# A change to a kernel

A Trainium2 kernel in raw Bass. Each change is traced through the code before it is run; then its result is given, and at the end why.

## The inputs

From the reference program:

~~~python
D_MODEL = 1024
BATCH = 1
SEQ = 512
DEPTH = 2
CHUNK = 64
Q_BLOCK = 128
N_A_LAYERS = DEPTH // 2
N_B_LAYERS = DEPTH - N_A_LAYERS
RWKV_HEAD = 64
RWKV_HEADS = D_MODEL // RWKV_HEAD
DECAY_LORA = 64
ICLR_LORA = 64
GATE_LORA = 160
LNX_EPS = 64e-5
MLA_HEADS = 16
QK_NOPE = 64
QK_ROPE = 32
V_HEAD = 64
Q_LORA = 384
KV_LORA = 256
ROPE_THETA = 10000.0
NEG_INF = -1e30
D_FF = 2816
CONV_W = 3
NORM_EPS = 1e-6
DEPTH_2 = 1
POOL_WIDTH = 512
POOL_WINDOWS = (2, 4, 8, 16)
N_POOL_GROUPS = len(POOL_WINDOWS)
POOL_GROUP = POOL_WIDTH // N_POOL_GROUPS
N_Q_HEADS = 8
N_KV_HEADS = 2
HEAD_DIM = 64
Q_GROUP = N_Q_HEADS // N_KV_HEADS
Q_WIDTH = N_Q_HEADS * HEAD_DIM
KV_WIDTH = N_KV_HEADS * HEAD_DIM
WINDOW = 128
BLOCK = 128
N_BRANCHES = 2
IN_WIDTH = POOL_WIDTH + Q_WIDTH + 2 * KV_WIDTH + N_BRANCHES * D_MODEL
D_FF_2 = ((8 * D_MODEL + 3 * 256 - 1) // (3 * 256)) * 256
EPS = 1e-6
_drawn_inputs = setup_inputs
def setup_inputs(seed=0):
    out = dict(first_inputs(seed))
    for name, value in second_inputs(seed + 1).items():
        if name != "x":
            out[name + "_2"] = value
    return out
def setup_inputs(seed=0):
    import zlib
    import numpy as np
    out = dict(_drawn_inputs(seed))
    spreads = {}
    factors = {'ffn_conv_b': 6.281,
     'a_w1': 8.0,
     'a_w2': 8.0,
     'norm_mix_2': 4.552,
     'pool_scale_2': 5.578,
     'sink_2': 64.0,
     'norm_ffn_2': 2.993}
    for name, (base, spread) in spreads.items():
        noise = np.random.default_rng([zlib.crc32(name.encode()), seed]).standard_normal(out[name].shape)
        drawn = base * np.exp(spread * noise) if base else spread * noise
        out[name] = __import__('jax').numpy.asarray(drawn.astype(out[name].dtype))
    for name, factor in factors.items():
        out[name] = (out[name] * factor).astype(out[name].dtype)
    return out
~~~

## The kernel

This version passes the check below. Parts that the changes do not touch are left out, as marked.

~~~python
from contextlib import ExitStack
import numpy as np
import concourse.bass as bass
from concourse import mybir
F32 = mybir.dt.float32
F32R = mybir.dt.float32r
ALU = mybir.AluOpType
ACT = mybir.ActivationFunctionType
AX = mybir.AxisListType
P = 128
T = 512
D = 1024
DT = D // P
TT = T // P
HEAD = 64
CHUNK = 64
NCH = T // CHUNK
# ... lines 18 to 20 left out
SLOTS = 4
# ... lines 22 to 25 left out
MLA_HEADS = 16
PAIRS = MLA_HEADS // 2
NOPE, ROPE = 64, 32
# ... lines 29 to 32 left out
PAD = 8
# ... lines 34 to 36 left out
    at, out = 0, {}
# ... lines 38 to 82 left out
ORDER = [p[0] for p in PHASES]
UNITS = {p[0]: p[1] for p in PHASES}
KS = {p[0]: p[2] for p in PHASES}
BY_SLOT = ("attn",)
STRAIGHT = ("r", "kl", "w_o", "in", "vt", "heads", "gpool", "bpool")
FENCES = ("kl",)
FLAT = [(name, u) for name in ORDER for u in range(UNITS[name])]
# ... lines 90 to 97 left out
START = starts()
FOLLOWS = dict(zip(ORDER, ORDER[1:] + ["end"]))
NORM_AT = {}
_first = 0
for _i, (_name, _n) in enumerate([("n_mix", 8), ("n_wo", 8), ("n_f0", 8), ("n_f0out", 8), ("n_mla", 8), ("n_ckv", 2),
# ... lines 103 to 106 left out
SUMMED = ("n_wo", "n_f0out", "n_ow", "n_f1out", "n_f2", "n_final")
ON_POOL = 6
SQ_USED_AT, _first = {}, 0
for _name, (_, _, _n) in NORM_AT.items():
    SQ_USED_AT[_name] = _first
    _first += 0 if _name in SUMMED else _n - 1
NORMED_AT, _first = {}, 0
# ... lines 114 to 120 stand in the diff
    _first += 0 if _name in LATE_NORM else _n
RESID_AT = {"w_o": 0, "f0": 8, "o_w": 16, "f1": 24}
HIDDEN_AT = {"f0": 0, "f1": FT, "f2": 2 * FT}
MIXES = {"r": (0, 0, "b"), "k": (1, 1, "a"), "w1": (2, 3, "b"), "a1": (3, 4, "b"), "g1": (4, 5, "b")}
V_MIX = 2
def tiles_of(name, i, r):
# ... lines 127 to 135 left out
    at = [f for f, (w, _) in enumerate(FILL2) if w == v][-1 if last else 0]
# ... lines 137 to 144 left out
def over_units(eng, name, body, ahead=None, peel=0, wide=False):
    n, first = UNITS[name], START[name]
    def one(i, r):
        if ahead is not None and wide and isinstance(i, int) and i == 0:
            for u in FIRST_AHEAD[r]:
                ahead_of(ahead, FLAT.index((name, u)))
        elif ahead is not None:
            v = r + LEAD
            ahead(name, i + v // SLOTS, v % SLOTS, first[v % SLOTS] + i + v // SLOTS)
        body(i, r, first[r] + i)
    main = 0 if name in STRAIGHT else max(n - (LEAD if ahead is not None else 0), 0) // SLOTS
    for i in range(peel):
        for r in range(SLOTS):
            one(i, r)
    if main > 1:
        with eng.Fori(peel, main) as i:
            for r in range(SLOTS):
                one(i, r)
    elif main == 1:
        for r in range(SLOTS):
            one(0, r)
    for u in range(SLOTS * main, n):
        if ahead is not None and wide and u < SLOTS:
            for later in FIRST_AHEAD[u]:
                ahead_of(ahead, FLAT.index((name, later)))
        elif ahead is not None:
            g = FLAT.index((name, u)) + LEAD
            if g < len(FLAT) and (FLAT[g][0] == name or name not in FENCES):
                ahead_of(ahead, g)
        body(u // SLOTS, u % SLOTS, first[u % SLOTS] + u // SLOTS)
def ahead_of(ahead, g):
    name, u = FLAT[g]
    ahead(name, u // SLOTS, u % SLOTS, START[name][u % SLOTS] + u // SLOTS)
# ... lines 178 to 180 left out
def build(nc, dram, out_d):
    with ExitStack() as ctx:
# ... lines 183 to 187 left out
        def at(name, shape, offset, dt=F32):
            return nc.alloc_sbuf_tensor_at(name, list(shape), dt, offset=offset)
        ROW = T * 4
        X0, M0, A0, B0, R0, W0 = (place(n) for n in (8 * ROW, 8 * ROW + 32, 16 * ROW, 16 * ROW, 16 * ROW, 24 * ROW))
        x = at("x", [P, DT, T], X0)
        m = at("m", [P, DT, T], M0)
        opnd = {n: (at(f"{n}_hi", [P, DT, T], o, F32R), at(f"{n}_lo", [P, DT, T], o + 8 * ROW, F32R))
# ... lines 195 to 203 left out
        tmp = [at(f"tmp{i}", [P, T], place(ROW)) for i in range(2)]
# ... lines 205 to 207 left out
        std = at("std", [P, T], STD0)
        RSTD0 = place(ROW)
        rstd = at("rstd", [P, T], RSTD0)
# ... lines 211 to 220 left out
        def vec(name, j, rows=slice(0, P)):
            return column(vecs, VEC[name][0], j, rows)
        def tile(buf, j, lo=0, hi=T, rows=slice(0, P)):
# ... lines 224 to 240 left out
        def region(*spans):
            return {"free": [base + ROW * i for base, lo, hi in spans for i in range(lo, hi)], "half": None}
        prep_rows = region((A0, 0, 16))
        core_rows = region((W0, 4, 8), (W0, 12, 16), (W0, 20, 24))
        kept_rows = region((M0, 0, 8), (B0, 8, 16))
# ... lines 246 to 253 left out
        assert kept_rows["free"].pop(0) + ROW == kept_rows["free"].pop(0)
        b_nat, rb = brb[:, 0, :, :], tuple(brb[:, 1, :, p * HEAD:(p + 1) * HEAD] for p in range(2))
        v_nat, u_nat = (scratch(kept_rows, n, (P, TT, P)) for n in "v_nat u_nat".split())
        r_dec, v_s, trans, r_hat = (scratch(kept_rows, n) for n in "r_dec v_s trans r_hat".split())
        states, gain = (scratch(kept_rows, n, (P, NCH, HEAD)) for n in "states gain".split())
        y_t, y_dev, y_sq, y_std, y_rstd, y_n = (scratch(kept_rows, n) for n in "y_t y_dev y_sq y_std y_rstd y_n".split())
# ... lines 260 to 265 stand in the diff
        kf = [[at(f"kf{e}{p}", [P, T], R0 + (10 + 2 * e + p) * ROW) for p in range(2)] for e in range(2)]
        qf = [[at(f"qf{e}{p}", [P, T], (R0, B0)[e] + (14 + p) * ROW) for p in range(2)] for e in range(2)]
        v_all = [at(f"v_all{n}", [P, TT, T], M0 + 4 * n * ROW) for n in range(2)]
        prob = [at(f"prob{i}", [P, T], B0 + i * ROW) for i in range(4)]
        prob_t = [at(f"prob_t{p}", [P, TT, P], B0 + (4 + p) * ROW) for p in range(2)]
        o_tok = at("o_tok", [P, 8, HEAD], B0 + 6 * ROW)
        stat = at("stat", [P, 64], place(256))
        ends = at("ends", [P, NCH, 1], place(32))
        ZW = T + 2 * PAD
        R1 = R0 + 6 * ROW + 4 * ZW * 4
        q2, k2, v2 = at("q2", [P, 4, T], R0), at("k2", [P, T], R0 + 4 * ROW), at("v2", [P, T], R0 + 5 * ROW)
        z2 = at("z2", [P, 4, ZW], R0 + 6 * ROW)
        pool_w = at("pool_w", [P, 4, P], R1)
        win = [at(f"win{i}", [P, ZW], R1 + ROW + ZW * 4 * i) for i in range(2)]
        S2 = R1 + ROW + 2 * ZW * 4
        assert S2 + 3 * 1536 <= R0 + 16 * ROW
        s2 = [at(f"s2{i}", [P, 3 * P], o) for i, o in enumerate((S2, S2 + 1536, S2 + 3072, SQ0))]
        p2t = [at(f"p2t{p}", [P, 3, P], o) for p, o in enumerate((SQ0 + ROW, STD0))]
# ... lines 284 to 288 left out
        bank = [ctx.enter_context(nc.psum_tensor(f"bank{b}", [P, T], F32)) for b in range(8)]
        def signals(text):
            return [ctx.enter_context(nc.semaphore(n)) for n in text.split()]
        w_loaded, w_high, w_split, unit_done, bank_free = (
            [ctx.enter_context(nc.semaphore(f"{n}{s}")) for s in range(SLOTS)]
            for n in ("w_loaded", "w_high", "w_split", "unit_done", "bank_free"))
        (const_loaded, x_loaded, x_back, sq_ready, sq_used, sum_ready, std_ready, rstd_ready, omu_ready) = signals(
            "const_loaded x_loaded x_back sq_ready sq_used sum_ready std_ready rstd_ready omu_ready")
        (pool_summed,) = signals("pool_summed")
        (resid_tmp, x_ready, normed_tmp, normed_high, normed_low, h_ready, out_ready, out_stored) = signals(
            "resid_tmp x_ready normed_tmp normed_high normed_low h_ready out_ready out_stored")
# ... lines 300 to 335 left out
        def lora_bank(q):
            return 3 if q else 4
        def kl_evacuated(eng, u):
            eng.wait_ge(bank_free[u % SLOTS], START["kl"][u % SLOTS] + u // SLOTS + 1)
        def fixed_wait(eng):
            eng.wait_ge(const_loaded, 32)
# ... lines 342 to 350 stand in the diff
            return (t // 2 + 1) * P
        def pool_split(dve, g):
            dve.wait_ge(pool_high, g + 1)
            dve.tensor_tensor(yp[1][:, g, :], tmp[0][:, :], yp[0][:, g, :].bitcast(F32), ALU.subtract)\
                .then_inc(pool_low, 1)
        def width2(t):
# ... lines 357 to 365 left out
        def _(sp):
# ... lines 367 to 371 left out
            def load(name):
                def body(i, r, c):
                    n = tiles_of(name, i, r)
                    src = dram[f"{name}{r}"][bass.ds(i, 1)] if name in BY_SLOT else dram[name][bass.ds(SLOTS * i + r, 1)]
# ... lines 376 to 398 left out
            for r in range(2):
                sp.wait_ge(unit_done[r], START["kl"][r] + 3)
# ... lines 401 to 434 left out
        def _(pool):
            for j in range(DT):
                for lv in range(1, LEVELS + 1):
                    for p in range(2):
                        if lv == 1:
                            pool.wait_ge(masked, j * 8 + (SCORES.index((p, 0)) + 1))
# ... lines 441 to 452 left out
            for n, name in enumerate(SUMMED):
                i, first, _ = NORM_AT[name]
                for j in range(1, ON_POOL):
                    pool.wait_ge(sq_ready, first + j + 1)
# ... lines 457 to 464 left out
        def _(act):
            def high(name, i, r, c):
                n = tiles_of(name, i, r)
                act.wait_ge(w_loaded[r], (c + 1) * 16)
                act.wait_ge(unit_done[r], c)
                act.activation(w_hi[r][:, 0:n, :], raw[r][:, 0:n, :], ACT.Copy).then_inc(w_high[r], 1)
            def square(name, source, j):
                i, first, n = NORM_AT[name]
                if j >= 2 and name in SUMMED:
                    act.wait_ge(pool_summed, SUMMED.index(name) * (ON_POOL - 1) + max(j - 2, 1))
                elif j >= 2:
                    act.wait_ge(sq_used, SQ_USED_AT[name] + j - 1)
                act.activation(sq[(first + j) % 2][:, :], source(j), ACT.Square).then_inc(sq_ready, 1)
            def root_mean(name):
                i, first, n = NORM_AT[name]
                act.wait_ge(sum_ready, i + 1)
                if i:
                    act.wait_ge(rstd_ready, i)
                act.activation(std[:, :], bank[7][:, :], ACT.Sqrt, scale=1.0 / (n * P),
                               bias=const("eps")).then_inc(std_ready, 1)
            def norm(name, source, ready):
                for j in range(NORM_AT[name][2]):
                    ready(j)
                    square(name, source, j)
# ... lines 489 to 495 stand in the diff
                    ready(j)
                    gained(tag, j)
                    square(name, lambda j: x[:, j, :], j)
                root_mean(name)
            def square_units(phase, name, source, read=None, tag=None, then=None):
                def body(i, r, c):
                    if read is not None:
                        act.wait_ge(unit_done[r], c + 1)
                        read(i, r).then_inc(bank_free[r], 1)
                    act.wait_ge(bank_free[r], c + 1)
                    square(name, source, SLOTS * i + r)
                    if tag is not None:
                        gained(tag, SLOTS * i + r)
                over_units(act, phase, body, high)
                if then is not None:
                    ahead_of(high, FLAT.index((then, 0)) + 2)
                root_mean(name)
                if then is not None and UNITS[then] > WIDE + 1:
                    ahead_of(high, FLAT.index((then, 0)) + 3)
            def normed(name, dst):
                first, n = NORMED_AT[name]
                for j in range(n):
                    act.wait_ge(normed_tmp, SCALED_AT[name] + j + 1)
                    act.activation(dst[0][:, j, :], tmp[j % 2][:, :], ACT.Copy).then_inc(normed_high, 1)
            def x_updated(name):
                return lambda j: act.wait_ge(x_ready, RESID_AT[name] + j + 1)
            def mix_base_of(phase, j, par):
                act.activation(sq[par][:, :], tile(hp, j, 1, T + 1), ACT.Copy,
                               scale=column(omu, MIXES[phase][1] * DT, j)).then_inc(mix_base, 1)
            def mix_high_of(phase, j, par):
                q, _, dst = MIXES[phase]
                act.wait_ge(mix_tmp, j + (q * DT + 1))
                act.activation(tile(opnd[dst][0], j), tmp[par][:, :], ACT.Copy).then_inc(mix_high, 1)
# ... lines 529 to 540 left out
            def read_out(name, write, mix=None):
                def body(i, r, c):
                    act.wait_ge(unit_done[r], c + 1)
# ... lines 544 to 550 left out
            norm("n_mix", lambda j: x[:, j, :], lambda j: act.wait_ge(x_loaded, 16 * DT))
# ... lines 552 to 565 left out
            def read_kl(i, r, c):
                u = SLOTS * i + r
                act.wait_ge(unit_done[r], c + 1)
                if KL[u] == "k":
                    n = KL[:u].count("k")
                    act.activation(k_t[:, n, :], bank[r][:, :], ACT.Copy).then_inc(bank_free[r], 1)
                else:
                    rows, dst, kind = {3: (slice(0, 64), lora_wa, ACT.Tanh), 7: (slice(64, P), lora_wa, ACT.Copy),
                                       10: (slice(0, P), lora_g0, ACT.Sigmoid),
                                       11: (slice(0, G_REST), lora_g1, ACT.Sigmoid)}[u]
                    act.activation(dst[rows, :], bank[r][rows, :], kind).then_inc(bank_free[r], 1)
# ... lines 577 to 586 left out
            def prep_inputs(q):
                act.wait_ge(lora_loaded, q * 32 + 32)
                act.activation(k_sq[:, :], tile(k_t, q), ACT.Square, scale=tv("k_k")).then_inc(ksq_ready, 1)
            def v_copy(q):
                act.wait_ge(v_done, q + 1)
                act.activation(v_s[:, :], bank[V_BANK][:, :], ACT.Copy).then_inc(vs_ready, 1)
# ... lines 593 to 601 left out
            def prep_decay(q, first=False):
# ... lines 603 to 606 left out
                act.activation(decay[:, :, 1:CHUNK + 1], c3, ACT.Exp, scale=-DECAY_C).then_inc(decay_ready, 1)
                act.activation(inv_decay[:, :], cum[:, :], ACT.Exp, scale=DECAY_C).then_inc(invdec_ready, 1)
                act.wait_ge(lora_done, q * 3 + 3)
                act.activation(tile(z_t, q), bank[lora_bank(q)][:, :], ACT.Copy).then_inc(ggate_ready, 1)
            def natural_copy(q, n):
                b, dst = ((0, a_nat), (1, b_nat), (2, k_nat), (3, v_nat))[n]
# ... lines 613 to 615 left out
            def unit_diagonals(q):
                if q:
                    act.wait_ge(wu_done, q * 2)
                for p in range(2):
                    act.activation(inv_t[p][:, :, :], const("ident_half").unsqueeze(1).broadcast_to([P, TT, HEAD]),
                                   ACT.Copy).then_inc(near_ready, 1)
# ... lines 622 to 636 left out
            def split_high(j):
                act.wait_ge(scored, DT * 8)
                act.wait_ge(tile_done, j + 1)
                act.activation(opnd["a"][0][:, j, :], z_t[:, j, :], ACT.Copy).then_inc(z_high, 1)
            def core(j, ahead=True):
                for lv in range(1, LEVELS + 1):
                    for p in range(2):
                        act.wait_ge(z_done, j * 2 * LEVELS + (2 * (lv - 1) + p + 1))
                        act.activation(prod[p][:, :, :], bank[4 - 4 * p][:, 0:TT * HEAD].rearrange("p (c n) -> p c n", c=TT),
                                       ACT.Copy).then_inc(prod_ready, 1)
# ... lines 647 to 696 left out
            for u in range(UNITS["w_o"]):
# ... lines 698 to 702 left out
                act.wait_ge(unit_done[r], c + 1)
                act.activation(m[:, u, :], bank[WO_BANK[u]][:, :], ACT.Copy).then_inc(bank_free[r], 1)
# ... lines 705 to 709 left out
            def ffn(tag):
                for p, kt in enumerate(PARTS):
                    hidden = HIDDEN_AT[tag] + sum(PARTS[:p])
                    def gate_up(i, r, c):
                        h = 2 * i + (hidden + r // 2)
                        if r % 2 == 0:
# ... lines 716 to 719 left out
                            else:
                                ft = 2 * i + (sum(PARTS[:p]) + r // 2)
                                base = VEC["conv"][0] + (0 if tag == "f0" else FT * 4)
                                act.wait_ge(gate_act, h)
                                act.activation(gconv[:, :], gpad[:, 2:T + 2], ACT.Identity,
                                               scale=column(vecs, base + 2, 4 * ft), bias=column(vecs, base + 3, 4 * ft))\
                                    .then_inc(gate_padded, 1)
                        else:
                            if tag != "f2":
                                act.wait_ge(conv_done, h + 1)
                                act.wait_ge(hid_tmp, h)
                                act.activation(gact[0][:, :], gconv[:, :], ACT.Gelu_apprx_tanh).then_inc(gate_act, 1)
                            act.wait_ge(hid_tmp, h + 1)
                            act.activation(tile(opnd["b"][0], 2 * i + r // 2), tmp[(r // 2) % 2][:, :], ACT.Copy)\
                                .then_inc(hid_high, 1)
                    wide = tag != "f2" and p == 0
                    over_units(act, f"{tag}gu{p}", gate_up, high, peel=int(wide), wide=wide)
# ... lines 737 to 753 stand in the diff
                    act.wait_ge(*((vt_done, n * (TT - 1) + e + 1) if e < TT - 1 else (unit_done[n], START["vt"][n] + 1)))
                    act.activation(v_all[n][:, c, :], bank[c][:, :], ACT.Copy)\
                        .then_inc(vt_free if e < TT - 1 else bank_free[n], 1)
            def head_high(u):
                if u < 3 * PAIRS + LEAD:
                    ahead_of(high, FLAT.index(("heads", 0)) + u)
            head_high(0)
            read_v(0)
            normed("cq", cq)
            head_high(1)
            read_v(1)
            def keys(i):
                r, c = head_unit(3 * i)
                act.wait_ge(unit_done[r], c + 1)
                if i >= 2:
                    act.wait_ge(s_done, 8 * (i - 1))
                act.activation(kf[i % 2][0][0:NOPE, :], bank[i % 2][0:NOPE, :], ACT.Copy).then_inc(k_ready, 1)
                act.activation(kf[i % 2][1][0:NOPE, :], bank[i % 2][NOPE:P, :], ACT.Copy).then_inc(bank_free[r], 1)
            def queries(i):
                r, c = head_unit(3 * i + 1)
                act.wait_ge(unit_done[r], c + 1)
                if i >= 2:
                    act.wait_ge(s_done, 8 * (i - 1))
                act.activation(qf[i % 2][0][0:NOPE, :], bank[1 - i % 2][0:NOPE, :], ACT.Copy).then_inc(q_nope, 1)
                act.activation(qf[i % 2][1][0:NOPE, :], bank[1 - i % 2][NOPE:P, :], ACT.Copy).then_inc(bank_free[r], 1)
# ... lines 779 to 783 left out
            def turned_copy(g):
                n = g % 8 // 2 + 1
                act.wait_ge(pt_done, g + 1)
                act.activation(prob_t[g % 2][:, 0:n, :], bank[6 + g % 2][:, 0:n * P].rearrange("p (c n) -> p c n", c=n),
                               ACT.Copy).then_inc(pt_ready, 1)
            def output_high(i):
                act.wait_ge(ot_done, i + 1)
                act.activation(opnd["a"][0][:, i, :], bank[3][:, :], ACT.Copy).then_inc(o_high, 1)
# ... lines 792 to 822 left out
            def pool_copy(g):
# ... lines 824 to 828 left out
                act.activation(yp[0][:, g, :], tmp[0][:, :], ACT.Copy).then_inc(pool_high, 1)
# ... lines 830 to 843 left out
            def turned_copy2(g):
                w = width2(g % 8)
                act.wait_ge(p2t_done, g + 1)
                act.activation(p2t[g % 2][:, 0:w, :], bank[4 + g % 2][:, 0:w * P].rearrange("p (c n) -> p c n", c=w),
                               ACT.Copy).then_inc(p2t_ready, 1)
# ... lines 849 to 851 left out
            def output2_high(j):
                act.wait_ge(ot2_done, j + 1)
                act.activation(ya[0][:, j, :], bank[7][:, :], ACT.Copy).then_inc(ya_high, 1)
# ... lines 855 to 875 left out
            def gate_attn(i, r, c):
# ... lines 877 to 880 left out
                else:
                    act.wait_ge(merged_tmp, n + 1)
                    act.activation(tile(opnd["c"][0], n), tmp[r // 2][:, :], ACT.Copy).then_inc(merged_high, 1)
            over_units(act, "attn", gate_attn, high)
            square_units("out", "n_f2", lambda j: x[:, j, :], tag="f2")
            ffn("f2")
            square_units("f2dn2", "n_final", lambda j: x[:, j, :])
        @block.vector
        def _(dve):
            def low(name, i, r, c):
                n = tiles_of(name, i, r)
                dve.wait_ge(w_high[r], c + 1)
# ... lines 893 to 908 stand in the diff
                    k = RESID_AT[name] + j
                    dve.scalar_tensor_tensor(tmp[j % 2][:, :], m[:, j, :], vec(gain[0], gain[1] + j), rstd[:, :],
                                             ALU.mult, ALU.mult).then_inc(resid_tmp, 1)
                    dve.wait_ge(resid_tmp, k + 1)
                    dve.tensor_tensor(x[:, j, :], x[:, j, :], tmp[j % 2][:, :], ALU.add).then_inc(x_ready, 1)
                    if tag and j:
# ... lines 915 to 924 stand in the diff
                scale(0)
                for j in range(n):
                    if j + 1 < n:
                        if j >= 1:
                            dve.wait_ge(normed_low, first + j)
                        scale(j + 1)
                    dve.wait_ge(normed_high, first + j + 1)
                    dve.tensor_tensor(dst[1][:, j, :], tmp[j % 2][:, :], dst[0][:, j, :].bitcast(F32),
                                      ALU.subtract).then_inc(normed_low, 1)
            def mix_tmp_of(phase, j, par):
                q, which, _ = MIXES[phase]
                dve.wait_ge(mix_base, j + (q * DT + 1))
                dve.scalar_tensor_tensor(tmp[par][:, :], tile(hp, j, 0, T), column(vecs, VEC["mu"][0] + which * DT, j),
                                         sq[par][:, :], ALU.mult, ALU.add).then_inc(mix_tmp, 1)
            def mix_low_of(phase, j, par):
                q, _, dst = MIXES[phase]
                dve.wait_ge(mix_high, j + (q * DT + 1))
                dve.tensor_tensor(tile(opnd[dst][1], j), tmp[par][:, :], tile(opnd[dst][0], j).bitcast(F32),
                                  ALU.subtract).then_inc(mix_low, 1)
# ... lines 944 to 946 left out
            def mix_tiles(phase):
                first = MIXES[phase][0] * DT
                if first:
                    dve.wait_ge(mix_low, first)
                mix_tmp_of(phase, 0, 0)
                for j in range(DT):
                    if j + 1 < DT:
                        if j:
                            dve.wait_ge(mix_low, first + j)
# ... lines 956 to 974 left out
                dve.scalar_tensor_tensor(hp[:, j, 1:T + 1], x[:, j, :], vec("norm_g", j), rstd[:, :],
                                         ALU.mult, ALU.mult).then_inc(h_ready, 1)
# ... lines 977 to 980 left out
            def mix_group(at_unit):
# ... lines 982 to 984 left out
                first = MIXES[phase][0] * DT
                dve.wait_ge(mix_low, first + lo)
                mix_tmp_of(phase, lo, lo % 2)
                for j in range(lo, hi):
                    if j + 1 < hi:
                        dve.wait_ge(mix_low, first + j)
# ... lines 991 to 1018 left out
            def prep_inverse(q, n):
                dve.wait_ge(prep_step, step(q, "kclamp"))
                dve.reciprocal(quarter(k_inv, n), quarter(k_clamp, n)).then_inc(prep_step, 1)
# ... lines 1022 to 1064 left out
            def masks(q):
# ... lines 1066 to 1069 left out
                for i, (p, n) in enumerate(SCORES):
                    dst, mask = ((ab, "strict"), (rb, "incl"), (ak, "strict"), (rk, "incl"))[n]
                    dve.wait_ge(scored, q * 8 + (i + 1))
                    dve.tensor_tensor(dst[p][:, :, :], halves_of(score_bank(p, n)), each(mask), ALU.mult).then_inc(masked, 1)
# ... lines 1074 to 1080 left out
            def output_root(j, n):
                dve.wait_ge(ystd_ready, j + 1)
                dve.reciprocal(quarter(y_rstd, n), quarter(y_std, n)).then_inc(norm_step, 1)
# ... lines 1084 to 1099 left out
            def split_low(j):
                dve.wait_ge(z_high, j + 1)
                dve.tensor_tensor(opnd["a"][1][:, j, :], z_t[:, j, :], opnd["a"][0][:, j, :].bitcast(F32),
                                  ALU.subtract).then_inc(z_low, 1)
            def core(j, ahead=True):
# ... lines 1105 to 1172 left out
                for ch in range(1, NCH - 1):
                    dve.wait_ge(carried, j * (NCH - 2) + ch)
                    dve.scalar_tensor_tensor(states[:, ch + 1, :], bank[ch % 2][:, 0:HEAD], ends[:, ch, 0:1],
                                             gain[:, ch, :], ALU.mult, ALU.add).then_inc(state_ready, 1)
# ... lines 1177 to 1218 left out
            def ffn(tag):
                for p, kt in enumerate(PARTS):
                    hidden = HIDDEN_AT[tag] + sum(PARTS[:p])
                    def gate_up(i, r, c):
                        h = 2 * i + (hidden + r // 2)
                        if r % 2 == 0:
                            dve.wait_ge(unit_done[r], c + 1)
# ... lines 1226 to 1242 left out
                        else:
                            dve.wait_ge(gate_act, h + 1)
                            dve.tensor_tensor(gact[0][:, :], gact[0][:, :], rstd[:, :], ALU.mult).then_inc(act_scaled, 1)
                            dve.wait_ge(unit_done[r], c + 1)
# ... lines 1247 to 1252 left out
                            dve.tensor_tensor(tile(opnd["b"][1], t), tmp[par][:, :], tile(opnd["b"][0], t).bitcast(F32),
                                              ALU.subtract).then_inc(bank_free[r], 1)
                    def read_down_proj(i, r, c):
                        t = SLOTS * i + r
                        dst = tile(x if tag == "f2" else m, t)
                        dve.wait_ge(unit_done[r], c + 1)
                        if p == 0 and tag != "f2":
                            dve.tensor_copy(dst, bank[r][:, :]).then_inc(bank_free[r], 1)
                        else:
                            ins = dve.tensor_tensor(dst, dst, bank[r][:, :], ALU.add)
                            ins.then_inc(bank_free[r], 1)
                    wide = tag != "f2" and p == 0
                    over_units(dve, f"{tag}gu{p}", gate_up, low, peel=int(wide), wide=wide)
                    if p:
                        wait_evacuated(dve, f"{tag}dn{p - 1}")
                    over_units(dve, f"{tag}dn{p}", read_down_proj, low)
                wait_evacuated(dve, f"{tag}dn{len(PARTS) - 1}")
            def x_tile(j):
                return x[:, j, :]
# ... lines 1272 to 1303 stand in the diff
            root("n_cq")
            for p in range(2):
                dve.tensor_copy(qf[1][p][QK:QK + TT, :], qf[0][p][QK:QK + TT, :]).then_inc(shared_rows, 1)
            head_low(0)
            normed("cq", lambda j: down_q[:, j, :], ("q_norm", 0), cq)
            head_low(1)
# ... lines 1310 to 1316 left out
            def rope_terms(i):
                r, c = head_unit(3 * i + 2)
                dve.wait_ge(unit_done[r], c + 1)
                dve.wait_ge(q_rope, 2 * i)
                rotate(bank[i % 2]).then_inc(bank_free[r], 1)
# ... lines 1322 to 1329 left out
            def output_scaled(i):
                dve.wait_ge(exp_done, 8 * i + 8)
                dve.reciprocal(stat[:, 32:40], sums_of(i)).then_inc(o_norm_step, 1)
                dve.wait_ge(o_norm_step, 2 * i + 1)
                dve.wait_ge(o_done, i + 1)
                dve.tensor_tensor(o_tok[:, :, :], bank[2][:, :].rearrange("p (t n) -> p t n", t=8),
                                  stat[:, 32:40].unsqueeze(2).broadcast_to([P, 8, HEAD]), ALU.mult).then_inc(o_norm_step, 1)
            def output_low(i):
                dve.wait_ge(o_high, i + 1)
                dve.tensor_tensor(opnd["a"][1][:, i, :], bank[3][:, :], opnd["a"][0][:, i, :].bitcast(F32),
# ... lines 1340 to 1346 stand in the diff
            head_low(6)
            maxima(0)
            maxima(1)
            for g in range(8 * PAIRS):
                i, t = g // 8, g % 8
                if g + 2 < 8 * PAIRS:
# ... lines 1353 to 1389 left out
            def pool_deviation(g):
                w = POOL_W[g]
                dve.wait_ge(bank_free[g], START["in"][g] + 1)
                dve.wait_ge(zeroed, 5)
                src, length, k = z2[:, g, :], ZW, 1
                while k < w:
                    dst = win[pool_steps[0] % 2]
                    stepped(dve.tensor_tensor(dst[:, 0:length - k], src[:, 0:length - k], src[:, k:length], ALU.add))
                    dve.wait_ge(pool_win, pool_steps[0])
                    src, length, k = dst, length - k, 2 * k
# ... lines 1400 to 1409 left out
                dve.tensor_tensor(dev2[:, :], dev2[:, :], z2[:, g, PAD:PAD + T], ALU.subtract).then_inc(pool_dev, 1)
            def pooling(i, r, c):
                u = SLOTS * i + r
                dve.wait_ge(unit_done[r], c + 1)
                if u < 6:
                    dst = z2[:, u, PAD:PAD + T] if u < 4 else (k2, v2)[u - 4][:, :]
                    dve.tensor_tensor(dst, bank[r][:, :], rstd[:, :], ALU.mult).then_inc(bank_free[r], 1)
# ... lines 1417 to 1445 left out
            def output2_scaled(j):
# ... lines 1447 to 1450 left out
                dve.reciprocal(inv2, den2).then_inc(o2_step, 1)
# ... lines 1452 to 1459 left out
            def gate_logits(v):
                r, c = unit2(v)
                dve.wait_ge(unit_done[r], c + 1)
                dve.tensor_tensor(m[:, v, :], bank[v % 2][:, :], rstd[:, :], ALU.mult).then_inc(bank_free[r], 1)
            def gated_pool(v):
                r, c = unit2(v)
                dve.wait_ge(unit_done[r], c + 1)
# ... lines 1467 to 1487 left out
            def merge(i, r, c):
                n, gate = 2 * i + r // 2, gates[r // 2]
                dve.wait_ge(unit_done[r], c + 1)
                if r % 2 == 0:
                    dve.wait_ge(bank_free[r + 1], i + START["attn"][r + 1])
                    dve.tensor_tensor(gate[:, :], bank[r][:, :], rstd[:, :], ALU.mult).then_inc(bank_free[r], 1)
                    return
                dve.wait_ge(gate_ready, n + 3)
                dve.tensor_tensor(tmp[r // 2][:, :], gate[:, :], bank[r][:, :], ALU.mult).then_inc(bank_free[r], 1)
                dve.wait_ge(bank_free[r], c + 1)
                dve.tensor_tensor(tmp[r // 2][:, :], tmp[r // 2][:, :], tile(m, n), ALU.add).then_inc(merged_tmp, 1)
                dve.wait_ge(merged_high, n + 1)
                dve.tensor_tensor(tile(opnd["c"][1], n), tmp[r // 2][:, :], tile(opnd["c"][0], n).bitcast(F32),
                                  ALU.subtract).then_inc(mix_b, 1)
            over_units(dve, "attn", merge, low)
            def add_out(i, r, c):
                t = SLOTS * i + r
                dve.wait_ge(unit_done[r], c + 1)
# ... lines 1506 to 1517 left out
        def _(pe):
            def dense(name, operand, ready=None, then=None, norm_of=None, wide=None, inside=None):
                def body(i, r, c):
                    hi, lo = operand(r)
                    kt = KS[name][r]
                    if wide is not None and isinstance(i, int) and SLOTS * i + r < WIDE:
                        if r == 0:
                            wide_start(name, (hi, lo), ready, wide)
                        return
                    pe.wait_ge(w_split[r], c + 1)
                    pe.wait_ge(bank_free[r], c)
                    for k in range(kt):
                        if inside is not None and isinstance(i, int) and i == 0:
                            inside(r, k)
                        if ready is not None and r == 0:
                            ready(r, k)
                        for n, (w, a) in enumerate(((w_hi, hi), (w_lo, hi), (w_hi, lo))):
                            mm = pe.matmul(bank[r][:, :], w[r][:, k, :], a[:, k, :],
                                           start=(k == 0 and n == 0), stop=(k == kt - 1 and n == 2))
                    mm.then_inc(unit_done[r], 1)
                    if then is not None:
                        then(i, r)
                    if norm_of is not None and SLOTS * i + r:
                        sum_squares(norm_of, SLOTS * i + r - 1)
                if norm_of is None:
                    over_units(pe, name, body, peel=int(UNITS[name] > SLOTS and name not in STRAIGHT and (wide is not None or inside is not None)))
                else:
                    for u in range(UNITS[name]):
                        body(u // SLOTS, u % SLOTS, START[name][u % SLOTS] + u // SLOTS)
                    sum_squares(norm_of, UNITS[name] - 1)
            def wide_start(name, operand, ready, norm):
                hi, lo = operand
                for u in range(WIDE):
                    pe.wait_ge(w_split[u], START[name][u] + 1)
                    pe.wait_ge(bank_free[u], START[name][u])
# ... lines 1553 to 1561 left out
            def sum_squares(name, j):
                i, first, n = NORM_AT[name]
# ... lines 1564 to 1578 left out
            def norm(name):
                for j in range(NORM_AT[name][2]):
                    sum_squares(name, j)
            def normed(name):
                return lambda r, k: pe.wait_ge(normed_low, NORMED_AT[name][0] + k + 1)
# ... lines 1584 to 1606 left out
            HP = [slice(0, HEAD), slice(HEAD, P)]
# ... lines 1608 to 1634 left out
            def w_o_steps(u, steps):
                r, c = u % SLOTS, START["w_o"][u % SLOTS] + u // SLOTS
                hi, lo = opnd["a"]
                for k in steps:
                    if k == 0:
# ... lines 1640 to 1642 left out
                        elif u == 7:
                            pe.wait_ge(bank_free[0], START["w_o"][0] + 1)
# ... lines 1645 to 1648 left out
                if k == DT - 1:
                    mm.then_inc(unit_done[r], 1)
# ... lines 1651 to 1659 left out
            def front(q, last=None):
# ... lines 1661 to 1675 left out
                for pair in SCORE_PAIRS:
                    for p, n in pair:
# ... lines 1678 to 1681 left out
                        if (p, n) == (0, 2):
                            pe.wait_ge(masked, q * 8 + (SCORES.index((0, 1)) + 1))
# ... lines 1684 to 1700 left out
            def core(j, ahead=True):
                q = j + 1
                for lv in range(1, LEVELS + 1):
# ... lines 1704 to 1713 left out
                    for p in range(2):
                        b = 4 - 4 * p
                        pe.wait_ge(prod_ready, j * 2 * LEVELS + (2 * (lv - 1) + p + 1))
                        if lv == 1:
                            pe.wait_ge(masked, j * 8 + (SCORES.index((p, 2)) + 1))
# ... lines 1719 to 1761 left out
                for c in range(TT):
                    for h in range(2):
                        for p in range(2):
                            dst = bank[1 - h][HP[p], :].rearrange("p (two c n) -> p two c n", two=2, c=TT)
# ... lines 1766 to 1848 left out
            def ffn(tag):
                for p, kt in enumerate(PARTS):
                    hidden = HIDDEN_AT[tag] + sum(PARTS[:p])
                    dense(f"{tag}gu{p}", lambda r: opnd["a"], normed(tag),
                          wide={"f0": "n_f0", "f1": "n_f1"}.get(tag) if p == 0 else None)
                    def hidden_low(r, k):
                        s = 1 + 2 * (k % 2)
                        pe.wait_ge(bank_free[s], START[f"{tag}gu{p}"][s] + k // 2 + 1)
# ... lines 1857 to 1866 stand in the diff
                pe.wait_ge(normed_low, NORMED_AT["ckv"][0] + 2)
                for e, tok in enumerate(V_ORDER):
                    if n:
                        pe.wait_ge(vt_free if e < TT - 1 else bank_free[0],
                                   e + 1 if e < TT - 1 else START["vt"][0] + 1)
                    elif tok < 3:
                        pe.wait_ge(bank_free[tok], START["vt"][tok])
                    for k in range(2):
                        for first, (w, a) in enumerate(((w_hi, ckv[0]), (w_lo, ckv[0]), (w_hi, ckv[1]))):
                            mm = pe.matmul(bank[tok][:, :], a[:, k, cols(tok)],
                                           w[r][:, TT * k:TT * (k + 1), :].rearrange("p g n -> p (g n)"),
                                           start=(k == 0 and first == 0), stop=(k == 1 and first == 2))
                    mm.then_inc(vt_done if e < TT - 1 else unit_done[r], 1)
# ... lines 1880 to 1883 left out
            def fill(step):
# ... lines 1885 to 1899 left out
                if k == HEAD_TILES[u % 3] - 1:
                    mm.then_inc(unit_done[r], 1)
# ... lines 1902 to 1937 left out
                pe.wait_ge(o_norm_step, 2 * i + 2)
                pe.wait_ge(o_low, i)
                for b in range(TT):
                    mm = pe.transpose(bank[3][:, cols(b)], o_tok[:, 2 * b:2 * b + 2, :].rearrange("p t n -> p (t n)"),
                                      const("ident"))
                mm.then_inc(ot_done, 1)
# ... lines 1944 to 1950 stand in the diff
            for g in range(8 * PAIRS):
                i, t = g // 8, g % 8
                if g + 2 < 8 * PAIRS:
                    scores(g + 2)
                turn_prob(g)
# ... lines 1956 to 1964 left out
            dense("o_w", lambda r: opnd["a"], lambda r, k: pe.wait_ge(o_low, k + 1), norm_of="n_ow")
            ffn("f1")
            def beside_in(i, r):
                u = SLOTS * i + r
                if u == 7:
                    pe.wait_ge(bank_free[1], START["in"][1] + 2)
# ... lines 1971 to 1983 left out
            def fill2(g):
                for v, k in FILL2[fill2_before(g):fill2_before(g + 1)]:
# ... lines 1986 to 1998 left out
                    if k == KS[name][0] - 1:
                        mm.then_inc(unit_done[r], 1)
# ... lines 2001 to 2056 left out
            dense("out", lambda r: opnd["c"], lambda r, k: pe.wait_ge(mix_b, k + 1), norm_of="n_f2")
# ... lines 2058 to 2105 left out
def lay_out(v):
# ... lines 2107 to 2111 left out
        per_tile(v["norm_g"]), per_tile(v["a_mu"][0]), per_tile(v["kv_norm_g"]), per_tile(v["kv_a_norm_g"]),
# ... lines 2113 to 2129 left out
    def ffn(tag, gate, up, down):
        g, u = units_of(gate), units_of(up)
        gu = np.stack([g, u], 1)
        first = 0
# ... lines 2134 to 2146 left out
    kv = v["kv_w_up"].reshape(256, MLA_HEADS, NOPE + HEAD)
# ... lines 2148 to 2168 left out
def kernel(**inputs):
# ... lines 2170 to 2173 left out
    dram = {n: nc.dram_tensor(f"in_{n}", a.shape, F32, kind="ExternalInput").ap() for n, a in arrays.items()}
# ... lines 2175 to 2179 left out
~~~

## The check

Each version is built for the chip and then run in the instruction-level simulator with its race detector on. The run must end, and the outputs must be finite and agree with the reference within bounds. A version can fail by a data race, a semaphore race, a deadlock, NaN or inf, wrong values, a read of memory that it has not written, or a refusal by the build. The simulator fills memory that was never written with NaN and refuses most reads of bytes that still belong to an earlier tile.

## Change 1, to the kernel above

~~~diff
--- before.py
+++ after.py
@@ -114,7 +114,7 @@
 for _name, _n in (("f0", 8), ("kv", 8), ("q", 8), ("ckv", 2), ("cq", 3), ("f1", 8), ("in", 8), ("f2", 8)):
     NORMED_AT[_name] = (_first, _n)
     _first += _n
-LATE_NORM = {"f0": ("norm_g", 16), "f1": ("norm_g", 48), "in": ("norm_mix", 0), "f2": ("norm_ffn", 0)}
+LATE_NORM = {"kv": ("kv_norm", 0), "q": ("norm_g", 32), "f0": ("norm_g", 16), "f1": ("norm_g", 48), "in": ("norm_mix", 0), "f2": ("norm_ffn", 0)}
 SCALED_AT, _first = {}, 0
 for _name, (_, _n) in NORMED_AT.items():
     SCALED_AT[_name] = _first
@@ -260,6 +260,7 @@
         decay = at("decay", [P, NCH, CHUNK + 1], G0)
         lora2 = at("lora2", [P, 3, P], G1)
         tvec = at("tvec", [P, len(TILE_VECS) + 1], place(32))
+        rstd_kv, k_rope = at("rstd_kv", [P, T], M0 + 5 * ROW), at("k_rope", [P, T], M0 + 6 * ROW)
         down_kv, down_q = at("down_kv", [P, 2, T], M0), at("down_q", [P, 3, T], A0)
         cq = (at("cq_hi", [P, 3, T], R0, F32R), at("cq_lo", [P, 3, T], R0 + 3 * ROW, F32R))
         ckv = (at("ckv_hi", [P, 2, T], R0 + 6 * ROW, F32R), at("ckv_lo", [P, 2, T], R0 + 8 * ROW, F32R))
@@ -342,9 +343,6 @@
         def wait_evacuated(eng, name):
             for s in range(SLOTS):
                 eng.wait_ge(bank_free[s], START[FOLLOWS[name]][s])
-        def read_down(act, name, dst, r):
-            act.wait_ge(unit_done[r], START[name][r] + 1)
-            act.activation(dst[:, r, :], bank[r][:, :], ACT.Copy).then_inc(bank_free[r], 1)
         def sums_of(i):
             return stat[:, 16 + 8 * (i % 2):24 + 8 * (i % 2)]
         def score_width(t):
@@ -489,7 +487,8 @@
                 root_mean(name)
             def gained(name, j):
                 vecs_at, first = LATE_NORM[name]
-                act.activation(opnd["a"][0][:, j, :], x[:, j, :], ACT.Copy, scale=vec(vecs_at, first + j))\
+                act.activation(opnd["b" if name == "q" else "a"][0][:, j, :], x[:, j, :], ACT.Copy,
+                               scale=vec(vecs_at, first + j))\
                     .then_inc(normed_high, 1)
             def late_norm(name, tag, ready):
                 for j in range(DT):
@@ -737,17 +736,23 @@
                     if p < len(PARTS) - 1:
                         over_units(act, f"{tag}dn{p}", lambda i, r, c: None, high)
             ffn("f0")
-            square_units("f0dn2", "n_f0out", lambda j: m[:, j, :])
-            norm("n_mla", lambda j: x[:, j, :], x_updated("f0"))
-            normed("kv", opnd["a"])
-            normed("q", opnd["b"])
-            def read_kvd(i, r, c):
-                if r < 2:
-                    read_down(act, "kvd", down_kv, r)
-            over_units(act, "kvd", read_kvd, high)
+            square_units("f0dn2", "n_f0out", lambda j: m[:, j, :], then="kvd")
+            for j in range(DT):
+                act.wait_ge(x_ready, RESID_AT["f0"] + j + 1)
+                gained("kv", j)
+                square("n_mla", lambda j: x[:, j, :], j)
+            for j in range(2):
+                gained("q", j)
+            root_mean("n_mla")
+            ahead_of(high, FLAT.index(("qd", 0)))
+            for j in range(2, DT):
+                gained("q", j)
+            for u in (1, 2):
+                ahead_of(high, FLAT.index(("qd", 0)) + u)
             norm("n_ckv", lambda j: down_kv[:, j, :], lambda j: act.wait_ge(bank_free[j], START["kvd"][j] + 1))
+            for u in (3, 4):
+                ahead_of(high, FLAT.index(("qd", 0)) + u)
             normed("ckv", ckv)
-            over_units(act, "qd", lambda i, r, c: read_down(act, "qd", down_q, r), high)
             norm("n_cq", lambda j: down_q[:, j, :], lambda j: act.wait_ge(bank_free[j], START["qd"][j] + 1))
             def read_v(n):
                 for e, c in enumerate(V_ORDER):
@@ -893,16 +898,17 @@
                 dve.wait_ge(unit_done[r], c)
                 dve.tensor_tensor(w_lo[r][:, 0:n, :], raw[r][:, 0:n, :], w_hi[r][:, 0:n, :].bitcast(F32),
                                   ALU.subtract).then_inc(w_split[r], 1)
-            def root(name):
+            def root(name, dst=rstd):
                 i = NORM_AT[name][0]
                 dve.wait_ge(std_ready, i + 1)
-                dve.reciprocal(rstd[:, :], std[:, :]).then_inc(rstd_ready, 1)
+                dve.reciprocal(dst[:, :], std[:, :]).then_inc(rstd_ready, 1)
                 dve.wait_ge(rstd_ready, i + 1)
             def gained_low(name, j):
                 vecs_at, first = LATE_NORM[name]
                 dve.wait_ge(normed_high, NORMED_AT[name][0] + j + 1)
-                dve.scalar_tensor_tensor(opnd["a"][1][:, j, :], x[:, j, :], vec(vecs_at, first + j),
-                                         opnd["a"][0][:, j, :].bitcast(F32), ALU.mult, ALU.subtract)\
+                hi, lo = opnd["b" if name == "q" else "a"]
+                dve.scalar_tensor_tensor(lo[:, j, :], x[:, j, :], vec(vecs_at, first + j),
+                                         hi[:, j, :].bitcast(F32), ALU.mult, ALU.subtract)\
                     .then_inc(normed_low, 1)
             def residual(name, gain, tag=None):
                 for j in range(DT):
@@ -915,10 +921,10 @@
                         gained_low(tag, j - 1)
                 if tag:
                     gained_low(tag, DT - 1)
-            def normed(name, src, gain, dst):
+            def normed(name, src, gain, dst, factor=rstd):
                 first, n = NORMED_AT[name]
                 def scale(j):
-                    dve.scalar_tensor_tensor(tmp[j % 2][:, :], src(j), vec(gain[0], gain[1] + j), rstd[:, :],
+                    dve.scalar_tensor_tensor(tmp[j % 2][:, :], src(j), vec(gain[0], gain[1] + j), factor[:, :],
                                              ALU.mult, ALU.mult).then_inc(normed_tmp, 1)
                 if first:
                     dve.wait_ge(normed_low, first)
@@ -1272,32 +1278,47 @@
             dve.memset(gpad[:, 0:2], 0.0).then_inc(zeroed, 1)
             dve.wait_ge(zeroed, 2)
             ffn("f0")
+            ahead_of(low, FLAT.index(("kvd", 0)) + 2)
             root("n_f0out")
-            residual("f0", ("norm_g", 24))
+            residual("f0", ("norm_g", 24), "kv")
+            for j in range(2):
+                gained_low("q", j)
             root("n_mla")
+            ahead_of(low, FLAT.index(("qd", 0)))
             dve.wait_ge(const_loaded, 16 * LOADS)
-            normed("kv", x_tile, ("kv_norm", 0), opnd["a"])
-            normed("q", x_tile, ("norm_g", 32), opnd["b"])
+            def read_down(name, dst, r):
+                dve.wait_ge(unit_done[r], START[name][r] + 1)
+                dve.tensor_tensor(dst[:, r, :], bank[r][:, :], rstd[:, :], ALU.mult).then_inc(bank_free[r], 1)
+            for r in range(2):
+                read_down("kvd", down_kv, r)
+            for j in range(2, DT):
+                gained_low("q", j)
+            for u in (1, 2):
+                ahead_of(low, FLAT.index(("qd", 0)) + u)
             rope_a, rope_b = gconv, gpad
             TOP, BOTTOM = slice(0, HEAD), slice(HEAD, P)
             def rotate(b):
                 dve.tensor_tensor(rope_a[BOTTOM, :], b[TOP, :], const("cossin", TOP), ALU.mult).then_inc(rope_term, 1)
                 return dve.tensor_tensor(rope_b[BOTTOM, 0:T], b[BOTTOM, :], const("cossin", BOTTOM), ALU.mult)
-            def kvd(i, r, c):
-                if r != 2:
-                    return
+            def shared_keys():
+                r, c = 2, START["kvd"][2]
                 dve.wait_ge(unit_done[r], c + 1)
-                rotate(bank[r]).then_inc(bank_free[r], 1)
+                dve.tensor_tensor(k_rope[:, :], bank[r][:, :], rstd[:, :], ALU.mult).then_inc(bank_free[r], 1)
+                dve.wait_ge(bank_free[r], c + 1)
+                rotate(k_rope).then_inc(shared_rows, 1)
                 dve.wait_ge(rope_term, 1)
-                dve.wait_ge(bank_free[r], c + 1)
+                dve.wait_ge(shared_rows, 1)
                 for e in range(2):
                     for p in range(2):
                         dve.tensor_tensor(kf[e][p][NOPE:QK, :], rope_a[NOPE:QK, :], rope_b[NOPE:QK, 0:T], ALU.add)\
                             .then_inc(shared_rows, 1)
-            over_units(dve, "kvd", kvd, low)
-            root("n_ckv")
-            normed("ckv", lambda j: down_kv[:, j, :], ("kv_a_norm", 0), ckv)
-            over_units(dve, "qd", lambda i, r, c: None, low)
+            root("n_ckv", rstd_kv)
+            normed("ckv", lambda j: down_kv[:, j, :], ("kv_a_norm", 0), ckv, rstd_kv)
+            for u in (3, 4):
+                ahead_of(low, FLAT.index(("qd", 0)) + u)
+            for r in range(3):
+                read_down("qd", down_q, r)
+            shared_keys()
             def head_low(u):
                 if u < 3 * PAIRS + LEAD:
                     ahead_of(low, FLAT.index(("heads", 0)) + u)
@@ -1340,7 +1361,7 @@
                                   ALU.subtract).then_inc(o_low, 1)
             for u in range(2, 5):
                 head_low(u)
-            dve.wait_ge(shared_rows, 6)
+            dve.wait_ge(shared_rows, 7)
             rope_terms(0)
             rope_sums(0)
             head_low(5)
@@ -1857,10 +1878,8 @@
                     dense(f"{tag}dn{p}", lambda r: opnd["b"], hidden_low,
                           norm_of={"f0": "n_f0out", "f1": "n_f1out", "f2": "n_final"}[tag] if p == len(PARTS) - 1 else None)
             ffn("f0")
-            norm("n_mla")
-            dense("kvd", lambda r: opnd["a"], normed("kv"))
-            norm("n_ckv")
-            dense("qd", lambda r: opnd["b"], normed("q"))
+            dense("kvd", lambda r: opnd["a"], normed("kv"), wide="n_mla")
+            dense("qd", lambda r: opnd["b"], normed("q"), lambda i, r: norm("n_ckv") if r == 0 else None)
             def values(n):
                 r, c = n, START["vt"][n]
                 pe.wait_ge(w_split[r], c + 1)
@@ -1944,7 +1963,7 @@
             pe.wait_ge(bank_free[1], START["vt"][1] + 1)
             for step in range(FILL_FIRST):
                 fill(step)
-            pe.wait_ge(shared_rows, 6)
+            pe.wait_ge(shared_rows, 7)
             pe.wait_ge(const_loaded, 16 * LOADS)
             scores(0)
             scores(1)
~~~

### Trace

1. Hunks in diff order.
- `LATE_NORM` gains `kv` and `q`, so `SCALED_AT` skips them.
- New SBUF names are `rstd_kv` at M0+5 rows and `k_rope` at M0+6 rows.
- The ACT helper `read_down` is removed.
- ACT `gained` selects operand `b` for `q`.
- The ACT body after `ffn("f0")` is rewritten: gained tiles of kv and q, squares of x for `n_mla`, explicit weight preparation. The evacuations of kvd and qd are removed from ACT.
- DVE `root` and `normed` take a destination and a factor; `gained_low` chooses its operand.
- The DVE body is rewritten: `read_down` times `rstd`, `shared_keys`, explicit `ahead_of(low, ...)`. Among the semaphores touched: `bank_free`, `unit_done`, `shared_rows`, `rope_term`, `normed_low`.
- Two waits on `shared_rows` go from 6 to 7.
- PE: kvd becomes wide with `n_mla`; `norm("n_ckv")` runs after qd unit 0.

2. Do the `normed_high` and `normed_low` counts keep their order? `NORMED_AT` gives f0 0, kv 8, q 16, ckv 24, cq 26. ACT issues kv 0..7, q 0,1, q 2..7, then `normed("ckv")`. DVE issues its lows in that same order. For q tile 2, DVE waits normed_high >= 16+2+1 = 19, which ACT's third q tile supplies. `SCALED_AT` becomes ckv 0 and cq 2, and DVE's `scale` increments `normed_tmp` twice for ckv before cq. These counts agree.

3. Is each weight unit prepared once? kvd has at least units 0, 1 and 2: the old code has `if r != 2: return` and then evacuates unit 2. qd has three units, by `down_q` of three tiles. The assignments of `LEAD` and `WIDE` are left out. With a lead of 2, f0dn2 prepares kvd 0 and 1; the new calls add kvd 2, qd 0, qd 1, qd 2, then offsets 3 and 4, which are vt 0 and vt 1. Both ACT and DVE name that same list in that same order, and `head_high(0)` continues with heads. The list is complete on that reading.

4. Does the wide start of kvd progress? DVE issues the low part of kvd 2 before `root("n_f0out")`, so `w_split[2]` arrives ahead of the residual. In `residual("f0", ..., "kv")` DVE waits for normed_high after each x tile; ACT waits x_ready j+1, copies, then squares. From j=2 ACT waits `sq_used`, supplied by PE's sum of `n_mla`; PE's k loop waits `normed_low` for the earlier tiles. The interior of `wide_start` is left out. On the printed lines nothing circular appears, and DVE's `gained_low(tag, j - 1)` trails ACT by one tile.

5. Are the new buffers safe? `rstd_kv` and `k_rope` lie in rows 5 and 6 of m. DVE last reads m in the f0 residual, and every product there is awaited through `resid_tmp`. `v_all[1]` covers rows 4 to 7 later: ACT's `read_v(1)` follows `normed("cq", cq)`, which needs `normed_tmp` from DVE after `shared_keys`; there DVE has waited `rope_term` 1 and `shared_rows` 1, so the reads of `k_rope` are complete. Overlap ruled out. `rotate(k_rope)` takes two SBUF inputs, both starting at partition 0 and then both at 64. They share a quadrant, so the Trainium skill's warning on VectorE inputs starting in different quadrants does not bite.

6. `shared_rows`: one from rotate, four from the sums, two from the qf copies, hence 7. Both printed waits say 7, and the new wait for 1 comes when only rotate has incremented on the printed lines.

7. The removed evacuations: who now frees each bank of kvd, and when? Banks 0 and 1 are read by `for r in range(2): read_down("kvd", down_kv, r)`, early enough. Bank 2 was freed by `rotate(bank[r]).then_inc(bank_free[r], 1)` inside the old kvd loop, before qd. Now its only release is in `shared_keys`: `dve.tensor_tensor(k_rope[:, :], bank[r][:, :], rstd[:, :], ALU.mult).then_inc(bank_free[r], 1)`. Does DVE reach that before it needs qd? Its order is `normed("ckv", ...)`, the two `ahead_of` calls, `for r in range(3): read_down("qd", down_q, r)`, and only then `shared_keys()`.

8. With numbers: let S = START["kvd"][2]. `bank_free[2]` stands at S on entry, because `wait_evacuated` of f0dn2 waits exactly START["kvd"][2]. kvd has one unit on slot 2, so START["qd"][2] = S+1. In `dense("qd", ...)`, which has no `wide`, the PE body for r=2 has `pe.wait_ge(bank_free[r], c)` with c = S+1. The increment from S to S+1 is the one in `shared_keys`. DVE's `read_down("qd", down_q, 2)` first executes `dve.wait_ge(unit_done[r], START[name][r] + 1)`, that is unit_done[2] >= S+2. That value comes only from PE's last matmul of qd unit 2.

9. Could anything break the circle? qd units 0 and 1 run: bank_free[0] and [1] were raised by the kvd reads, and `then` runs `norm("n_ckv")` after unit 0. That satisfies DVE's `root("n_ckv", rstd_kv)` and `normed("ckv", ...)`, so DVE does arrive at r=2. ACT no longer raises bank_free in kvd or qd; its `norm("n_cq", ...)` only waits bank_free[j], up to j=2, and joins the stall. DVE issues in program order, so `shared_keys` cannot overtake `read_down`. PE cannot pass its own wait. The one other printed line of these phases that increments `bank_free[2]` is that of `read_down` itself, behind its own wait on `unit_done[2]`.

10. Weighing: PE waits for DVE to free bank 2 of kvd, while DVE waits for PE to finish qd unit 2. This holds on every schedule, regardless of timing. Races or wrong values in the surrounding changes were not found; the m-row overlap and the operand counts closed. The forecast is a deadlock in the qd phase, at `pe.wait_ge(bank_free[2], START["qd"][2])` against DVE's `unit_done[2]` wait.

Verdict before the run: it deadlocks (chance of passing: 3 in 100).

### Result

The version deadlocked.

~~~text
DeadlockException: Deadlock detected!
simulate(): machine quiescent with 44 timeline(s) still parked — deadlock:
  core 0 I-15590: parked on SemWait { wait: SyncWait { sync_type: semaphore, id: 118, ant_name: Some("bank_free2"), wait_mode: sem_ge_imm, wait_value: Some(25), wait_reg: None }, receive_overhead_ns: 29 }
  core 0 I-15
~~~

## Trying a fix

Steps 7 to 9 found this. The message's bank_free2 is `bank_free[2]`; its 25 fits step 8's S+1, likely, since START is left out. The text is cut after this entry. `shared_keys()` must precede the qd reads; there it still follows `normed("ckv", ...)`.

~~~diff
--- before.py
+++ after.py
@@ -1317,7 +1317,7 @@
             for u in (3, 4):
                 ahead_of(low, FLAT.index(("qd", 0)) + u)
+            shared_keys()
             for r in range(3):
                 read_down("qd", down_q, r)
-            shared_keys()
             def head_low(u):
                 if u < 3 * PAIRS + LEAD:
~~~

`shared_keys()` needs only kvd unit 2, so bank 2 is released before DVE waits for qd unit 2. Its `rstd` is still that of `n_mla`, and `shared_rows` still totals 7. `k_rope` is still read before the cq tiles. The risk is a second fault that the deadlock hid, in the wide start or the vt preparation, whose code is partly left out. The printed waits favour a pass. Chance of passing: 84 in 100.

The patched version passed the check.

The passing run confirms that releasing bank 2 ahead of the qd reads ends the deadlock; the patched version was not run on a chip. It cures the fault and keeps the change. `shared_keys()` need only precede the read at r=2, not every qd read; placing it first gives up running those of tiles 0 and 1 before the rotation. `START = starts()` is printed; `starts()` itself is left out.

## Why change 1 failed

The rule is the code's own wait order: DVE has to release a slot's bank before its first wait on that slot's next unit. Before the change, `rotate(bank[r]).then_inc(bank_free[r], 1)` inside DVE's kvd loop released bank 2, and the qd reads were on ACT.

On a chip (not run) the same semaphore waits would hang too: the Trainium skill's page "Debugging Trainium Hangs" lists unsatisfiable dependencies or semaphore waits as a cause.

The trace in hindsight. Steps 7 and 8 decided it, and both hold. The 25 itself cannot be recomputed, since the body of `starts()` is left out. Step 3 rested on an assumed lead of 2 and step 4 on the left-out interior of `wide_start`; neither carried the verdict. The patched version keeps the new buffers, the `shared_rows` total of 7 and the weight list, so the result supports those closures in the simulator only.

To carry over. When the evacuation of a PSUM bank, or of the next unit in that bank, is moved within an engine's program or to another engine, check that the engine that releases the bank does so before any wait of its own that only the next matmul unit in that bank can satisfy.
